# A change to a kernel

A Trainium2 kernel in raw Bass. Each change is traced through the code before it is run; then its result is given, and at the end why.

## The inputs

From the reference program:

~~~python
D_MODEL = 1024
BATCH = 1
SEQ = 1024
DEPTH = 2
GRID_W = 64
N_HEADS = 16
HEAD_DIM = D_MODEL // N_HEADS
NA_ROWS = 8
NA_COLS = 16
NA_QCOLS = NA_COLS
NA_KCOLS = 2 * NA_COLS
GQA_KV_HEADS = 4
GQA_GROUP = N_HEADS // GQA_KV_HEADS
Q_BLOCK = 128
ROPE_THETA = 10000.0
ROPE_PAIRS = HEAD_DIM // 4
N_GROUPS = 4
EXPERTS_PER_GROUP = 8
N_EXPERTS = N_GROUPS * EXPERTS_PER_GROUP
TOP_K = 2
D_EXPERT = D_MODEL // 2
MOE_BLOCK = 128
N_MIXERS = 2
N_NA_LAYERS = (DEPTH + 1) // 2
N_GQA_LAYERS = DEPTH // 2
DEEPNORM_ALPHA = (2 * DEPTH) ** 0.25
DEEPNORM_BETA = (8 * DEPTH) ** -0.25
ADA_INIT = 0.2
LN_EPS = 1e-5
RMS_EPS = 1e-6
DEPTH_2 = 1
CHUNK = 64
MLA_WIDTH = D_MODEL // 2
MLA_V_DIM = 64
MLA_HEADS = MLA_WIDTH // MLA_V_DIM
MLA_QK_NOPE = 64
MLA_QK_ROPE = 32
MLA_Q_RANK = D_MODEL // 4
MLA_KV_RANK = D_MODEL // 8
GDN_WIDTH = D_MODEL // 4
GDN_HEAD_DIM = 64
GDN_HEADS = GDN_WIDTH // GDN_HEAD_DIM
GDN_CONV = 4
POOL_WIDTH = D_MODEL - MLA_WIDTH - GDN_WIDTH
POOL_GROUPS = 4
def setup_inputs(seed=0):
    out = dict(first_inputs(seed))
    for name, value in second_inputs(seed + 1).items():
        if name != "x":
            out[name + "_2"] = value
    return out
def setup_inputs(seed=0):
    import zlib
    import numpy as np
    out = dict(_drawn_inputs(seed))
    spreads = {}
    factors = {'ada_b': 3.514,
     'na_rpb': 5.571,
     'gqa_q_norm': 8.0,
     'gqa_k_norm': 8.0,
     'moe_b_group': 5.332,
     'moe_b_expert': 4.68,
     'mla_q_norm_2': 8.0,
     'mla_kv_norm_2': 7.638,
     'gdn_a_log_2': 3.067,
     'gdn_out_norm_2': 19.689,
     'pool_scale_2': 10.57,
     'router_b_group_2': 28.07,
     'router_b_expert_2': 6.434}
    for name, (base, spread) in spreads.items():
        noise = np.random.default_rng([zlib.crc32(name.encode()), seed]).standard_normal(out[name].shape)
        drawn = base * np.exp(spread * noise) if base else spread * noise
        out[name] = __import__('jax').numpy.asarray(drawn.astype(out[name].dtype))
    for name, factor in factors.items():
        out[name] = (out[name] * factor).astype(out[name].dtype)
    return out
~~~

## The kernel

This version passes the check below. Parts that the changes do not touch are left out, as marked.

~~~python
import math
from contextlib import ExitStack
import numpy as np
import concourse.bass as bass
from concourse import mybir
P = 128
F32 = mybir.dt.float32
I32 = mybir.dt.int32
U32 = mybir.dt.uint32
ALU = mybir.AluOpType
ACT = mybir.ActivationFunctionType
AX = mybir.AxisListType
ds = bass.ds
S = 1024
D = 1024
TILES = S // P
GRID_W = 64
HEAD = 64
# ... lines 19 to 36 left out
    def sb(self, name, shape, dt=F32):
        return self.stack.enter_context(self.nc.sbuf_tensor(f"{self.name}_{name}", shape, dt))
    def ps(self, name, shape, dt=F32):
        return self.stack.enter_context(self.nc.psum_tensor(f"{self.name}_{name}", shape, dt))
    def sem(self, name):
        self.sems.append(self.nc.alloc_semaphore(f"{self.name}_{name}"))
        return self.sems[-1]
    def credit(self, pool, sems, source):
        spare = self.sb("spare", [1, 16])
        for sem in sems:
# ... lines 47 to 60 left out
    for _ in range(count):
# ... lines 62 to 75 left out
def pair_attention(nc, name, qT, kT, v, oT, ident, ahead, *, heads, kv_heads):
    PAIRS, SHARE = heads // 2, heads // kv_heads
    UNITS = PAIRS * TILES
    TURN = 3
    natural = oT.rearrange("p j (r g c) -> p j g r c", g=TILES, c=GRID_W // TILES)
    with Stage(nc, name) as st:
# ... lines 82 to 99 left out
        with st.block() as block:
            @block.sync
            def _(sp):
                for dst, row in ahead:
                    sp.dma_start(dst, row).then_inc(ahead_in, 16)
                sp.wait_ge(ahead_in, 16 * len(ahead))
            @block.tensor
            def _(pe):
# ... lines 108 to 113 left out
                def score(n):
                    j, t = n // TILES, n % TILES
                    for c in range(2):
                        for h in range(2):
                            half = slice(h * HEAD, (h + 1) * HEAD)
# ... lines 119 to 158 left out
            def _(dve):
# ... lines 160 to 163 left out
                def inverse(n):
                    dve.wait_ge(p_ready, 2 * n + 2)
                    dve.reciprocal(inv[:, n % 2], total[:, n % 2].unsqueeze(2).to_broadcast([P, 2, HEAD])).then_inc(r_ready, 1)
# ... lines 167 to 184 left out
            def _(act):
# ... lines 186 to 195 left out
                    copy(inv_rows[:, :], out[:, P:2 * P]).then_inc(rb_done, 1)
                exponentials(0)
                for n in range(UNITS):
                    if n + 1 < UNITS:
                        exponentials(n + 1)
                    evacuate_probs(act, n, 1, copy)
                    if n:
                        spread(n - 1)
# ... lines 204 to 210 stand in the diff
    wv = w.rearrange("(c p) n -> p c n", p=P)
# ... lines 212 to 232 stand in the diff
        mm_done, mm_cp = st.sem("mm_done"), [st.sem(f"mm_cp{e}") for e in range(2)]
        row_added, stored = st.sem("row_added"), [st.sem(f"stored{j}") for j in range(2)]
        zeroed, cleared, spread = st.sem("zeroed"), st.sem("cleared"), st.sem("spread")
        mw = v.rearrange("p (s a) n -> p s (a n)", s=RING)
        def quarter_of(q):
# ... lines 238 to 245 stand in the diff
            @block.sync
            def _(sp):
                def load_step(s):
                    q, k = s // KC + 1, s % KC
                    weights, bias, _, _ = quarter_of(q)
# ... lines 251 to 257 stand in the diff
                def load_weights(c):
# ... lines 259 to 271 stand in the diff
                for s in range(RING, STEPS):
                    if s in (18, 34, 50):
                        load_weights(2 + (18, 34, 50).index(s))
                    load_step(s)
                load_weights(5)
                for tile, src in keep["loads"]:
                    sp.dma_start(tile, src).then_inc(kept_in, 16)
                sp.wait_ge(kept_in, 16 * len(keep["loads"]))
            @block.gpsimd
            def _(pool):
                pool.memset(ones[:, :], 1.0).then_inc(ones_set, 1)
                pool.memset(zero[:, :], 0.0).then_inc(zeroed, 1)
                pool.wait_ge(zeroed, 1)
                pool.wait_ge(mm_done, 1)
# ... lines 286 to 291 left out
                    pool.dma_start(spread_table[8 * r:8 * r + 8, :, :], table[:, :, 15 - r:31 - r, :].rearrange("c h r k -> c h (r k)")).then_inc(spread, 16)
                for q in range(1, QUARTERS):
                    dst = quarter_of(q)[3]
                    pool.wait_ge(row_added, q)
                    pool.dma_start(dst, row[0:P:32, q % 2]).then_inc(stored[q % 2], 16)
                pool.wait_ge(spread, 16 * 24)
                for j in range(2):
# ... lines 299 to 317 stand in the diff
                        pe.wait_ge(row_added, q - 1)
                    for g in range(4):
                        last = pe.matmul(mp[32 * g:32 * g + 32, :], ones[:, :], total[:, q % 2, g * CW:(g + 1) * CW], start=True, stop=True)
                    last.then_inc(row_done, 1)
# ... lines 322 to 353 stand in the diff
                if c < 4:
                    i, half = place_of(n)
                    dst = (qT if c < 2 else kT)[:, c % 2 * 4 + i, half * 512:(half + 1) * 512]
                else:
# ... lines 358 to 392 stand in the diff
                    dve.wait_ge(mw_in[s % RING], 16 * (s // RING + 1))
                    if k == 0:
                        if q >= 3:
                            dve.wait_ge(row_done, q - 2)
                        dve.tensor_scalar(total[:, q % 2], mw[:, s % RING], by, None, ALU.mult).then_inc(weighed, 1)
                    else:
                        dve.wait_ge(weighed, s)
                        dve.scalar_tensor_tensor(total[:, q % 2], mw[:, s % RING], by, total[:, q % 2], ALU.mult, ALU.add).then_inc(weighed, 1)
                def add_row(q):
# ... lines 402 to 405 left out
                    dve.tensor_tensor(row[:, q % 2], mp[:, :], brow[:, q % 2], ALU.add).then_inc(row_added, 1)
                dve.wait_ge(act_done, 1)
                for n in range(ITEMS):
                    if n % 2 == 0:
                        evacuate_item(dve, n, dve.tensor_copy, lambda o, i: dve.tensor_scalar(o, i, -HEAD ** -0.5, None, ALU.mult))
                    if n % 4 == 2 and 1 <= n // 4 < QUARTERS:
# ... lines 412 to 415 left out
def neighbour_pairs(nc, name, a, spread_table, qT, kT, v, flat, ident, raw, w_out, ahead):
    H, PAIRS = 16, 8
    UNITS = PAIRS * TILES
    HALO = 3 * P
    with Stage(nc, name) as st:
# ... lines 421 to 430 left out
        m_in, built, ahead_in = st.sem("m_in"), st.sem("built"), st.sem("ahead_in")
# ... lines 432 to 439 left out
        with st.block() as block:
            @block.sync
            def _(sp):
                sp.dma_start(mask[:, :, :], a["na_masks"]).then_inc(m_in, 16)
# ... lines 444 to 446 left out
                for dst, row in ahead:
                    sp.dma_start(dst, row).then_inc(ahead_in, 16)
                for j in range(PAIRS):
                    sp.wait_ge(s_ready, 2 * TILES * (j + 1))
                    sp.dma_start(kT[:, j], w_out[j * P:(j + 1) * P, :]).then_inc(ahead_in, 16)
                sp.wait_ge(ahead_in, 16 * (len(ahead) + PAIRS))
            @block.gpsimd
            def _(pool):
                pool.wait_ge(m_in, 16)
# ... lines 456 to 462 left out
            def _(pe):
                def score(n):
# ... lines 465 to 468 left out
                    for h in range(2):
                        half = slice(h * HEAD, (h + 1) * HEAD)
# ... lines 471 to 510 left out
            def _(dve):
# ... lines 512 to 522 left out
                def inverse(n):
                    dve.wait_ge(p_ready, 2 * n + 2)
                    dve.reciprocal(inv[:, n % 2], total[:, n % 2].unsqueeze(2).to_broadcast([P, 2, HEAD])).then_inc(r_ready, 1)
                def scaled_out(n):
                    j, g, s = n // TILES, n % TILES, n % 2
                    dve.wait_ge(rb_done, n + 1)
                    dve.tensor_tensor(qT[:, j, g * P:(g + 1) * P], out[s][:, 0:P], inv_rows[:, s], ALU.mult).then_inc(o_done, 1)
# ... lines 530 to 567 left out
def last_norm(nc, name, x, given, alpha, x_out, pairs, gates, ident):
    HALF, DEEP = D // 2, 4
    with Stage(nc, name) as st:
        each = st.sb("each", [P, 2, TILES, P])
        g, b = given
        xt, first, second = (st.sb(n, [P, TILES, D]) for n in ("xt", "first", "second"))
# ... lines 574 to 577 left out
        x_in, y_in, o_st = ([st.sem(f"{n}{t}") for t in range(TILES)] for n in ("x_in", "y_in", "o_st"))
        scaled, y_done, z_done, summed, mean_done, warmed = (
            st.sem(n) for n in ("scaled", "y_done", "z_done", "summed", "mean_done", "warmed"))
        squared, eps_added, inv_done, root_done, centred, o_done = (
            st.sem(n) for n in ("squared", "eps_added", "inv_done", "root_done", "centred", "o_done"))
        with st.block() as block:
            @block.sync
            def _(sp):
                for t in range(TILES):
                    for k, dst in enumerate((first, second)):
                        sp.dma_start(dst[:, t], pairs[k * S + t * P:k * S + (t + 1) * P, :]).then_inc(y_in[t], 16)
                    sp.dma_start(xt[:, t], x[t * P:(t + 1) * P, :]).then_inc(x_in[t], 16)
# ... lines 590 to 600 left out
            def _(pe):
                pe.wait_ge(scaled, 1)
# ... lines 603 to 612 left out
            def _(act):
                act.activation(warm[:, :], ident[:, 0:1], ACT.Sqrt).then_inc(warmed, 1)
                def add_up(t):
                    act.wait_ge(z_done, t + 1)
                    if t > 0:
                        act.wait_ge(summed, t)
                    act.activation(spare[:, 0], z[:, t % DEEP], ACT.Copy, accum_out=total[:, t:t + 1]).then_inc(summed, 1)
# ... lines 620 to 635 left out
            def _(dve):
                def combine(t):
# ... lines 638 to 641 left out
                    dve.wait_ge(x_in[t], 16)
# ... lines 643 to 659 left out
                dve.tensor_tensor(each[:, :, :, :].rearrange("p k t q -> p (k t) q"), ident[:, :].unsqueeze(1).to_broadcast([P, 2 * TILES, P]),
                                  gates[:, :, :].rearrange("p k t -> p (k t)").unsqueeze(2).to_broadcast([P, 2 * TILES, P]), ALU.mult).then_inc(scaled, 1)
# ... lines 662 to 670 left out
def norm_qkv(nc, name, x, given, alpha, x_out, pairs, gates, w, q_gain, k_gain, a, qT, kT, v, scale):
    KC, HALF, TURN, HQ, HK = D // P, D // 2, 2, 16, 4
    NH = HQ + HK
    W, QKW = w.shape[1], NH * HEAD
    GROUPS = W // 512
    FILLS = 5
    out_rows = x_out.rearrange("(r g c) n -> g r c n", g=TILES, c=GRID_W // TILES)
    with Stage(nc, name) as st:
        ident = a["kept_ident"]
        wt = st.sb("wt", [P, KC, W])
# ... lines 681 to 685 left out
        hT = st.sb("hT", [P, 2, KC, P])
        qk, turned_qk, sq, out = st.sb("qk", [P, 2, QKW]), st.sb("turned_qk", [P, QKW]), st.sb("sq", [P, QKW]), st.sb("out", [P, D + 2 * HK * HEAD])
        gain, cos, sin = st.sb("gain", [P, 2, HEAD]), st.sb("cos", [P, 2, TILES, HEAD]), st.sb("sin", [P, 2, TILES, HEAD])
        ms, iv, rn = (st.sb(n, [P, NH]) for n in ("ms", "iv", "rn"))
        acc = [st.ps(f"acc{j}", [P, GROUPS, 512]) for j in range(2)]
        turn = [st.ps(f"turn{j}", [P, 512]) for j in range(TURN)]
        warmed, t_in, tables, shaping = (st.sem(n) for n in ("warmed", "t_in", "tables", "shaping"))
        w_in = [st.sem(f"w_in{c}") for c in range(GROUPS)]
        x_in, y_in, x_st = ([st.sem(f"{n}{j}") for j in range(2)] for n in ("x_in", "y_in", "x_st"))
        lifted, nv, rt, sd, h_ready, x_ready = (st.sem(n) for n in ("lifted", "nv", "rt", "sd", "h_ready", "x_ready"))
        turned, evac, mm_done, qkv_cp, squared = (st.sem(n) for n in ("turned", "evac", "mm_done", "qkv_cp", "squared"))
# ... lines 697 to 706 left out
        with st.block() as block:
            @block.sync
            def _(sp):
                for j in range(2):
                    sp.dma_start(xt[:, j], x[j * P:(j + 1) * P, :]).then_inc(x_in[j], 16)
                    for k, dst in enumerate((z, y2)):
                        sp.dma_start(dst[:, j], pairs[k * S + j * P:k * S + (j + 1) * P, :]).then_inc(y_in[j], 16)
                for c in range(GROUPS):
                    sp.dma_start(wt[:, :, c * 512:(c + 1) * 512], w.rearrange("(c p) n -> p c n", p=P)[:, :, c * 512:(c + 1) * 512]).then_inc(w_in[c], 16)
                for dst, src in ((cos[:, 0], rows(a["cos_grid"])), (sin[:, 0], rows(a["sin_grid"])),
                                 (gain[:, 0], q_gain.partition_broadcast(P)), (gain[:, 1], k_gain.partition_broadcast(P))):
                    sp.dma_start(dst, src).then_inc(t_in, 16)
                for t in range(TILES):
                    sp.wait_ge(x_ready, t + 1)
                    sp.dma_start(out_rows[t], y2[:, t % 2]).then_inc(x_st[t % 2], 16)
                    if t + 2 < TILES:
                        sp.wait_ge(turned, fills["h", t, 1] + 1)
                        sp.dma_start(xt[:, t % 2], x[(t + 2) * P:(t + 3) * P, :]).then_inc(x_in[t % 2], 16)
# ... lines 725 to 727 left out
            def _(pool):
                for t in range(2, TILES):
                    pool.wait_ge(x_ready, t - 1)
                    pool.wait_ge(x_st[t % 2], 16 * (t // 2))
                    for k, dst in enumerate((z, y2)):
                        pool.dma_start(dst[:, t % 2], pairs[k * S + t * P:k * S + (t + 1) * P, :]).then_inc(later_in[t % 2], 16)
            @block.tensor
            def _(pe):
# ... lines 736 to 742 left out
                def turn_h(t):
                    pe.wait_ge(h_ready, t + 1)
# ... lines 745 to 750 left out
                def project(t, c):
                    if t == 0:
                        pe.wait_ge(w_in[c], 16)
# ... lines 754 to 757 left out
                    last.then_inc(mm_done, 1)
# ... lines 759 to 773 left out
            def _(act):
                copy = lambda o, i: act.activation(o, i, ACT.Copy)
                def lift(t):
                    act.wait_ge(x_in[t % 2], 16 * (t // 2 + 1))
                    act.activation(xt[:, t % 2], xt[:, t % 2], ACT.Copy, scale=alpha).then_inc(lifted, 1)
# ... lines 779 to 781 left out
                def spread_h(t):
                    for n in range(2):
                        f = fills["h", t, n]
                        act.wait_ge(turned, f + 1)
                        copy(hT[:, t % 2, 4 * n:4 * n + 4], turn[f % TURN][:, :].rearrange("p (k s) -> p k s", k=4)).then_inc(evac, 1)
                def spread_qk(t):
                    cols = slice(t * P, (t + 1) * P)
                    for n in range(3):
                        f = fills["qk", t, n]
                        act.wait_ge(turned, f + 1)
                        src = turn[f % TURN][:, :].rearrange("p (k s) -> p k s", k=4)
# ... lines 793 to 901 left out
def norm_mix(nc, name, x, given, alpha, x_out, pairs, gates, room, w, q_gain, kv_gain, w_uq, w_ukv, a, padded, qT, kT, v, scale):
    KC, HALF, TURN, MH, DK = D // P, D // 2, 2, 8, 96
    RQ, RKV, RR = 256, 128, 32
    LAT = RQ + RKV + RR
    W = w.shape[1]
    COLS = ((0, LAT), (LAT, LAT + 512), (LAT + 512, LAT + 1024), (LAT + 1024, W))
    GROUPS, UPS = len(COLS), 5
    proj = padded[GDN_TAPS - 1:, :]
    with Stage(nc, name) as st:
        ident = a["kept_ident"]
        wt = st.sb("wt", [P, KC, W])
# ... lines 913 to 918 left out
        hT = st.sb("hT", [P, 2, KC, P])
# ... lines 920 to 923 left out
        ms, iv, rn, krt = st.sb("ms", [P, 2]), st.sb("iv", [P, 2]), st.sb("rn", [P, 2]), st.sb("krt", [P, RR])
        zero = st.sb("zero", [GDN_TAPS - 1, 3 * GDN_W])
        acc = [st.ps(f"acc{c}", [P, 512]) for c in range(GROUPS)]
# ... lines 927 to 929 left out
        w_in = [st.sem(f"w_in{c}") for c in range(GROUPS)]
        x_in, y_in, x_st, v_st = ([st.sem(f"{n}{j}") for j in range(2)] for n in ("x_in", "y_in", "x_st", "v_st"))
        lifted, nv, rt, sd, h_ready, x_ready = (st.sem(n) for n in ("lifted", "nv", "rt", "sd", "h_ready", "x_ready"))
        turned, evac, mm_done, pr_cp, lat_cp, summed = (st.sem(n) for n in ("turned", "evac", "mm_done", "pr_cp", "lat_cp", "summed"))
        lv, lat_root, lat_ready, up_done, up_cp, qv, q_ready = (st.sem(n) for n in ("lv", "lat_root", "lat_ready", "up_done", "up_cp", "qv", "q_ready"))
        pr_st, zeroed, z_st, blank = st.sem("pr_st"), st.sem("zeroed"), st.sem("z_st"), st.sem("blank")
        half = lambda u, f: u[..., f * (RR // 2):(f + 1) * (RR // 2)]
# ... lines 937 to 1203 left out
def latent_attention(nc, name, qT, kT, v_dram, ident, ahead, *, heads, dk, taps, shifted):
    PAIRS = heads // 2
    UNITS = PAIRS * TILES
    TURN = 3
    first, fills = [], 0
# ... lines 1209 to 1369 left out
def norm_loads(given, wr, mod, part, ln_g, ln_b, mod_next, part_next, w_router):
    row = lambda v, n: v[0, n * D:(n + 1) * D].partition_broadcast(P)
    sources = row(mod, part), ln_g.partition_broadcast(P), ln_b.partition_broadcast(P), row(mod_next, part_next), row(mod_next, part_next + 1)
    return list(zip(given, sources)) + [(wr, w_router.rearrange("(c p) n -> p c n", p=P))]
def out_norm(nc, name, wt, wr, given, x, alpha, x_out, h_out, keep, srcT, place=lambda k: k, room=None):
    KC, HALF, TURN = D // P, D // 2, 3
    R = wr.shape[2]
    gate, g, b, shift, scale = given
    with Stage(nc, name) as st:
# ... lines 1379 to 1382 left out
        hT = st.sb("hT", [P, 2, KC, P]) if room is None else room[:, 0:2, :].rearrange("p j (k s) -> p j k s", k=KC)
        acc = [st.ps(f"acc{j}", [P, D]) for j in range(2)]
        turn = [st.ps(f"turn{j}", [P, 512]) for j in range(TURN)]
        lp = st.ps("lp", [P, 512])
        x_in = [st.sem(f"x_in{j}") for j in range(2)]
        turned, evac, mm_done, l_done, l_cp = (st.sem(n) for n in ("turned", "evac", "mm_done", "l_done", "l_cp"))
        ones_added, z_done, dv, rt, x_ready, h_ready = (st.sem(n) for n in ("ones_added", "z_done", "dv", "rt", "x_ready", "h_ready"))
# ... lines 1390 to 1501 left out
HALF_P = P // 2
# ... lines 1503 to 1514 left out
        pair = [(i, [(2 * i, 0, HALF_P), (2 * i + 1, HALF_P, HALF_P)]) for i in range(pairs)]
# ... lines 1516 to 1522 left out
        first, last = {}, {}
        for n, (_, parts) in enumerate(self.blocks):
# ... lines 1525 to 1534 left out
        free, uses, before = [-1] * slots, [0] * slots, [None] * slots
# ... lines 1536 to 1545 left out
SMALL, GROUP = 16, 3
def mixture(nc, name, keep, bt, constants, h, wg, wu, wd, pairs, layer, row_table, gate_row, ahead, layout):
    F = wg.shape[-1]
    KC, FC = D // P, F // P
    UNIT = KC * F
    RING, SPILL_BLOCKS, TURNS = layout.slots, layout.spill, layout.spill // GROUP
    G, E, T, X = N_GROUPS, PER_GROUP, TILES, N_EXPERTS
# ... lines 1553 to 1555 left out
    place_of, N, LISTED = layout.place, layout.N, layout.listed
# ... lines 1557 to 1561 left out
    DEEP = 4 if layout.joint else 3
    ident, cst, raw, tok_id = (keep[n] for n in ("ident", "cst", "raw", "tok_id"))
    with Stage(nc, name) as st:
        sb = st.sb
        x, xT = sb("x", [P, DEEP, D]), sb("xT", [P, 2, KC, P])
# ... lines 1567 to 1577 left out
        sel, le, le2 = listed("sel", [P, T, G, E]), listed("le", [P, T, E]), listed("le2", [P, T, E])
        first, best = listed("first", [P, T, E]), [in_hid(f"best{k}", [P, T]) for k in range(2)]
# ... lines 1580 to 1582 left out
        both, upto, sums = listed("both", [P, T, X]), listed("upto", [P, T, X]), in_hid("sums", [P, X])
# ... lines 1584 to 1593 left out
        pl, ps, turns = sb("pl", [1, X], U32), sb("ps", [1, SPILL_BLOCKS], U32), sb("turns", [1, 1], U32)
        tri, ones, across = listed("tri", [P, P]), listed("ones", [P, P]), in_sg("across", [P, P])
# ... lines 1596 to 1608 left out
        x_in, stored = [st.sem(f"x_in{j}") for j in range(DEEP)], [st.sem(f"stored{j}") for j in range(2)]
        w_in = [st.sem(f"w_in{j}") for j in range(RING)]
# ... lines 1611 to 1618 left out
        half = [slice(0, 4), slice(4, 8)]
# ... lines 1620 to 1624 left out
        col = lambda v, n: v.unsqueeze(2).to_broadcast([P, T, n])
# ... lines 1626 to 1641 left out
        at = {}
# ... lines 1643 to 1672 left out
                    step(dve.tensor_tensor(both[:, :, :].rearrange("p t (g e) -> p t g e", g=G), chosen, by_group(first[:, :, :]), ALU.mult), "both")
# ... lines 1674 to 2080 left out
GDN_TAPS = 4
GDN_HELD = {"early": [11776], "z": [TILES, GDN_W], "square": [6, P], "small": [8, 64], "ab": [TILES, 2 * GDN_H], "al": [GDN_H], "dtb": [GDN_H], "og": [64]}
def pool_mix(nc, name, proj, first, a, w, scale, mixT, ahead):
    G, C = w.shape[0], w.shape[1]
    W = G * C
    with Stage(nc, name) as st:
        p = st.sb("p", [P, TILES, W])
        band = st.sb("band", [P, 3, G, P])
        wt, sc = st.sb("wt", [C, G, C]), st.sb("sc", [P, G // 2])
        dT = st.sb("dT", [C, 2, G, P])
        dps = [st.ps(f"dps{j}", [P, 512]) for j in range(2)]
        mps = [st.ps(f"mps{j}", [P, 512]) for j in range(2)]
        l_in, d_done, cp, m_done, scaled, ahead_in = (st.sem(n) for n in ("l_in", "d_done", "cp", "m_done", "scaled", "ahead_in"))
# ... lines 2094 to 2137 left out
def gdn_loads(held, padded, first, first_ab, first_z, conv_w, a_log, dt_bias, out_gain, a):
    W, H = GDN_W, GDN_H
# ... lines 2140 to 2143 left out
    for s in range(GDN_TAPS):
        loads.append((early[:, 6144 + s * 3 * W:6144 + (s + 1) * 3 * W], conv_w[s].partition_broadcast(P)))
        for t in range(2):
            at = (t * GDN_TAPS + s) * 3 * W
            loads.append((early[:, at:at + 3 * W], padded[t * P + s:(t + 1) * P + s, first:first + 3 * W]))
    return loads
def gdn_views(held, flat):
    W = GDN_W
# ... lines 2152 to 2154 left out
    acc = early[:, 9216:9216 + 6 * W].rearrange("p (j n) -> p j n", j=2)
    homes = [flat[:, t * 3 * W:(t + 1) * 3 * W] for t in range(5)] + [acc[:, 0], acc[:, 1], xt[:, 1, 0]]
    return xt, cw, homes
def gdn(nc, name, padded, first, a, mixT, room, flat_room, held, past_keys):
    H, W = GDN_H, GDN_W
    HALF = TILES // 2
    LEVELS = 6
    N = 2 * TILES
    C = 64
    with Stage(nc, name) as st:
        sb = st.sb
# ... lines 2166 to 2178 left out
        kT = keys[:, 4096:6144].rearrange("p (n w) -> p n w", w=P)
# ... lines 2180 to 2185 left out
        dec, at = sb("dec", [P, TILES * H, C]), past_keys[:, 6:8, :].rearrange("p h (n w) -> p (h n) w", w=C)
# ... lines 2187 to 2195 left out
        ms, inv, rn = (spot(2 * n, 2) for n in range(3))
        ms2, inv2, rn2 = (spot(n, 1) for n in range(6, 9))
        ps = st.ps("ps", [P, 8, 512])
        su_v, su_a, su_p, dec_ready, gl_ready, z_ready = (st.sem(n) for n in ("su_v", "su_a", "su_p", "dec_ready", "gl_ready", "z_ready"))
        silu_done, squared, summed = (st.sem(n) for n in ("silu_done", "squared", "summed"))
        inv_ready, rn_ready, normed, kb_ready, scaled = (st.sem(n) for n in ("inv_ready", "rn_ready", "normed", "kb_ready", "scaled"))
        turned, turns_copied, atqk_done, at_ready, qk_ready = (st.sem(n) for n in ("turned", "turns_copied", "atqk_done", "at_ready", "qk_ready"))
        pair = lambda n: [st.sem(f"{n}{f}") for f in range(2)]
# ... lines 2204 to 2217 left out
        items = lambda f: slice(16 * f, 16 * f + 16)
        by_head = lambda v: v.rearrange("p (t h) w -> p t h w", h=H)
        half = lambda c: slice(c * C, (c + 1) * C)
# ... lines 2221 to 2225 left out
        with st.block() as block:
            @block.vector
            def _(dve):
# ... lines 2229 to 2247 left out
                def last_decay():
                    dve.wait_ge(su_a, 7)
                    for c in range(2):
                        for hp in range(2):
                            part = glx[half(hp), c].rearrange("p (t g h) -> p t g h", t=TILES, g=2)[:, :, :, hp]
# ... lines 2253 to 2264 left out
                def scale_keys(f):
# ... lines 2266 to 2273 left out
                    dve.tensor_tensor(by_head(VR[:, it, 0:C]), v_, per_head(beta, f), ALU.mult).then_inc(scaled, 1)
                    if f == 0:
                        negative_keys()
                    dve.tensor_tensor(by_head(VR[:, it, C:2 * C]), k_, per_head(nbe, f), ALU.mult).then_inc(scaled, 1)
                def scale_rest(f):
                    t, it = slice(HALF * f, HALF * f + HALF), items(f)
                    q_, k_ = (heads(qkv[:, t, n * W:(n + 1) * W]) for n in range(2))
                    dve.tensor_tensor(heads(qd[:, t]), q_, per_head(eg, f), ALU.mult).then_inc(scaled, 1)
                    dve.tensor_tensor(by_head(KQ[:, it, 0:C]), k_, per_head(kdf, f), ALU.mult).then_inc(scaled, 1)
                def decayed(f):
# ... lines 2284 to 2287 left out
                    dve.tensor_tensor(at[:, it], banks(0, 4, P)[:, :, 0:C], dec[:, it], ALU.mult).then_inc(at_ready, 1)
                    dve.tensor_tensor(KQ[:, it, C:2 * C], banks(0, 4, P)[:, :, C:2 * C], dec[:, it], ALU.mult).then_inc(qk_ready, 1)
                def level_input(lv, f):
                    it = items(f)
                    dve.tensor_tensor(e[lv % 2][:, it], at[:, it], each(masks[:, lv], 16), ALU.mult).then_inc(e_ready[f], 1)
# ... lines 2293 to 2369 left out
            def _(act):
# ... lines 2371 to 2392 left out
                def copy_turns(f):
                    n = 4 * HALF * f
                    act.wait_ge(turned, f + 1)
                    for m in range(2):
                        k0 = 8 * f + 4 * m
                        act.activation(kT[:, k0:k0 + 4].rearrange("p n w -> p (n w)"), ps[:, 3 * m], ACT.Copy).then_inc(turns_copied, 1)
                        act.activation(KQT[:, 2 * k0:2 * k0 + 8, 0:C], banks(3 * m + 1, 1, C), ACT.Copy).then_inc(turns_copied, 1)
                        act.activation(KQT[:, 2 * k0:2 * k0 + 8, C:2 * C], banks(3 * m + 2, 1, C), ACT.Copy).then_inc(turns_copied, 1)
                def silu(t):
                    act.activation(qkv[:, t], homes[t], ACT.Silu).then_inc(silu_done, 1)
# ... lines 2403 to 2414 left out
                act.activation(z[:, :, :], z[:, :, :], ACT.Silu).then_inc(z_ready, 1)
                act.wait_ge(z_ready, 1)
                for lv in range(1, LEVELS):
                    for f in range(2):
                        act.wait_ge(t_done[f], lv + 1)
                        act.activation(tt[:, items(f)], banks(T_BANK[f], 2, C), ACT.Copy).then_inc(tt_ready[f], 1)
# ... lines 2421 to 2455 left out
            def _(pe):
# ... lines 2457 to 2529 left out
                pe.wait_ge(scaled, 8)
# ... lines 2531 to 2537 left out
                for f in range(2):
                    pe.wait_ge(uw_v[f], 2)
                    pe.wait_ge(uw_a[f], 2)
                    for slot in range(4):
                        if slot >= 2:
                            pe.wait_ge(mq_slot, 4 * f + slot - 1)
                        for g in range(2):
                            tiles = [(c, hp, HALF * f + (slot + 2 * c) % 4, 2 * g + hp) for hp in range(2) for c in range(2)]
                            for c, hp, t, h in tiles:
                                col = (2 * c + g) * P
                                pe.matmul(ps[half(hp), t, col:col + P], UW[half(c), 4 * t + h, C:2 * C], KQ[half(c), 4 * t + h], start=True, stop=False)
                            for c, hp, t, h in tiles:
                                col = (2 * c + g) * P
# ... lines 2551 to 2624 left out
def rope_tables():
    f32 = np.float32
    t = np.arange(S)
    half = HEAD // 4
# ... lines 2629 to 2635 left out
    return {"cos_grid": np.cos(grid2).reshape(S, HEAD)[order], "sin_grid": (np.sin(grid2) * sign[None, None, :, None]).reshape(S, HEAD)[order],
            "cos_line": np.cos(line2).reshape(S, 2 * half), "sin_line": (np.sin(line2) * sign[None, :, None]).reshape(S, 2 * half)}
def gdn_tables():
    j, i = np.arange(P)[:, None], np.arange(P)[None, :]
    same = j // 64 == i // 64
    square = [same & (j <= i), j == i // 64 * 64 + 63, same, -1.0 * (j == i), (j == 63) & (i == i), (j == 127) & (i == i)]
    j, i = np.arange(P)[:, None] % 64, np.arange(64)[None, :]
    levels = [(j // (2 * s) == i // (2 * s)) & (j // s % 2 == 0) & (i // s % 2 == 1) for s in (1, 2, 4, 8, 16, 32)]
    small = [j == i, np.where(i < j, NEG, 0.0)] + levels
    return {"gdn_square": np.stack(square, axis=1).astype(np.float32), "gdn_small": np.stack(small, axis=1).astype(np.float32)}
def pool_bands():
    out = np.zeros((P, 3, 4, P), np.float32)
    s, t = np.arange(P)[:, None], np.arange(P)[None, :]
    for g, win in enumerate((2, 4, 8, 16)):
# ... lines 2650 to 2652 left out
        out[:, 2, g] = inside / np.minimum(t + 1, win) - (s == t)
    return out
def column_order():
    return np.arange(S).reshape(S // GRID_W, TILES, GRID_W // TILES).transpose(1, 0, 2).reshape(-1)
def window_masks():
    p, d, r, c = np.ix_(np.arange(P), np.arange(3), np.arange(16), np.arange(8))
    start = np.clip(p // 8 - 4, 0, 8)
    row = (r >= start) & (r < start + 8)
    step = 8 * (d - 1) + c - p % 8
    inner, edge = row & (step >= -8) & (step < 8), row & (step == step)
    return np.stack([np.where(m, 0.0, -NEG).reshape(P, -1) for m in (inner, edge)], axis=1).astype(np.float32)
def host_constants():
    f32 = np.float32
    part = np.arange(P)
    moe = [np.arange(N_GROUPS, 0, -1), np.arange(PER_GROUP, 0, -1), P * np.arange(TILES), np.arange(N_EXPERTS)]
    moe = [np.tile(np.concatenate(moe), (P, 1)), part[:, None], part[:, None] + P * np.arange(TILES)[None, :] - UNUSED_ROW]
    for tops in range(2):
        layout = Layout(tops, 18)
        moe += [np.pad(np.array(v), (0, P - N_EXPERTS))[:, None] for v in (layout.start, layout.cap, layout.stair)]
    moe += [part[:, None] + P * np.arange(TILES)[None, :] - UNUSED_ROW + k * S for k in range(2)]
# ... lines 2673 to 2679 stand in the diff
        "moe_const": moe.astype(f32),
        "across": np.tile(part, (P, 1)).astype(f32),
        **rope_tables(),
        **gdn_tables(),
        "pool_band": pool_bands(),
        "tok_id": np.stack([part[:, None] + P * np.arange(TILES)[None, :] + k * S for k in range(2)], axis=1).astype(np.uint32),
    }
def build(nc, a, out):
# ... lines 2688 to 2693 left out
def stages(nc, a, out, keep):
# ... lines 2695 to 2702 left out
    keep["loads"] = [(tile[:, :], src) for tile, src in keep["loads"]]
    lasting = keep["flat"].rearrange("p (a b) -> p a b", b=P)
    behind = [keep["flat"][:, n * D:(n + 1) * D] for n in range(1, 5)]
    for number, bias in enumerate((a["b_router"][0], a["b_router"][1], a["b_router_2"][0])):
# ... lines 2707 to 2709 left out
    with nc.sbuf_tensor("q0T", [P, D // P, S], F32) as q0T:
        with nc.sbuf_tensor("k0T", [P, D // P, S], F32) as k0T, nc.sbuf_tensor("v0", [P, TILES, D], F32) as v0:
            front(nc, "front", a, a["na_w_qkv"][0],
                  [(a["ada_w"][0], a["ada_b"][0:1], 0, mod0), (a["ada_w"][1], a["ada_b"][1:2], 0, mod1), (a["w_mod_2"][0], a["b_mod_2"][0:1], 1, mod2)],
# ... lines 2714 to 2742 left out
    RQ, RKV, RR, MH, NOPE = 256, 128, 32, 8, 64
# ... lines 2744 to 2752 left out
    with nc.sbuf_tensor("mixT", [P, D // P, S], F32) as mixT:
        with nc.sbuf_tensor("k2", [P, MH, S], F32) as k2:
# ... lines 2755 to 2757 left out
            with ExitStack() as around:
                past_values = Room(keep["flat"][:, 4096:])
                held = {n: past_values.take([P] + GDN_HELD[n]) for n in ("square", "small", "ab", "og")}
                held.update({n: around.enter_context(nc.sbuf_tensor(f"gdn_{n}", [P] + shape, F32)) for n, shape in GDN_HELD.items() if n not in held})
# ... lines 2762 to 2769 left out
                     norm_loads(given, wr, mod2, 2, a["ln1_g_2"][0], a["ln1_b_2"][0], mod2, 3, a["w_router_2"][0]))
            out_norm(nc, "n4", w2, wr, given, x4, alpha_2, x5, h5, keep, mixT, place=lambda k: 2 * k if k < 4 else 2 * k - 7)
    moe("m2", 2, h5, a["moe_w_gate_2"], a["moe_w_up_2"], a["moe_w_down_2"], 0, mod_row(mod2, 5), (a["ln2_g_2"][0], a["ln2_b_2"][0]), tops=1)
    last_norm(nc, "n5", x5, behind[0:2], alpha_2, out[0], shared["pairs"], keep["gates"], keep["ident"])
def kernel(**inputs):
    import concourse.bacc as bacc
    from concourse.bass_utils import run_bass_kernel_spmd
    nc = bacc.Bacc("TRN2", target_bir_lowering=False, num_devices=1)
# ... lines 2778 to 2784 stand in the diff
    inputs["w_router_2"] = np.concatenate([inputs["router_w_group_2"], inputs["router_w_expert_2"]], axis=-1)
    inputs["b_router_2"] = np.concatenate([inputs["router_b_group_2"], inputs["router_b_expert_2"]], axis=-1)
    for name, value in {**inputs, **host_constants()}.items():
        value = np.ascontiguousarray(value)
        arrays["in_" + name] = value
        aps[name] = nc.dram_tensor("in_" + name, value.shape, mybir.dt.from_np(value.dtype), kind="ExternalInput").ap()
    out = nc.dram_tensor("out_0", (1, S, D), F32, kind="ExternalOutput").ap()
    build(nc, aps, out)
    r = run_bass_kernel_spmd(nc, [arrays], core_ids=[0])
    return r.results[0]["out_0"]
~~~

## The check

Each version is built for the chip and then run in the instruction-level simulator with its race detector on. The run must end, and the outputs must be finite and agree with the reference within bounds. A version can fail by a data race, a semaphore race, a deadlock, NaN or inf, wrong values, a read of memory that it has not written, or a refusal by the build. The simulator fills memory that was never written with NaN and refuses most reads of bytes that still belong to an earlier tile. The race detector takes semaphore waits and drains, with what follows from them, as order. Queue order serves between TensorE's matmuls and transposes, except in the row-tile case below; on another engine it does not order a compute instruction's write after an earlier compute instruction's read, whatever the distance. It also counts as data races, when nothing orders them, two engines on one PSUM bank and 32-partition quadrant, reads included; two matmuls from different row tiles of one tiling mode into one bank and quadrant; and two Pool instructions in which different Q7 cores both read or both write the same 16 partitions, the cores being counted from each operand's start partition. A wait on an engine's compute instruction covers its earlier compute instructions. Most reads of SBUF or PSUM bytes last written under another tensor's name are refused, padding included.

## Change 1, to the kernel above

~~~diff
--- before.py
+++ after.py
@@ -204,7 +204,7 @@
                     evacuate_probs(act, n, 3, copy)
                 spread(UNITS - 1)
 def front(nc, name, a, w, mods, table, spread_table, keep, qT, kT, v):
-    KC, CW, QW, FIRST, RING = D // P, 512, 2048, 4, 4
+    KC, CW, QW, RING, BANKS = D // P, 512, 2048, 4, 4
     QUARTERS = len(mods) * (6 * D // QW)
     STEPS, ITEMS = KC * (QUARTERS - 1), 48
     H, R, C = a["na_rpb"].shape[1:]
@@ -212,21 +212,23 @@
     xT = a["x_turned"].rearrange("(c p) s -> p c s", p=P)
     flat_table = table.rearrange("c h r k -> (c h r k)").rearrange("(p n) -> p n", p=P)
     with Stage(nc, name) as st:
-        sel, ones = st.sb("sel", [P, 4]), st.sb("ones", [P, 32])
-        ccol, cact = st.sb("ccol", [P, 2, KC]), st.sb("cact", [P, 2, KC])
-        bcol, col = st.sb("bcol", [P, 2 * KC]), st.sb("col", [P, 2 * KC])
+        first_cols, ones = st.sb("first_cols", [P, 4 * KC + 1]), st.sb("ones", [P, 32])
+        ccol = first_cols[:, 0:2 * KC].rearrange("p (n c) -> p n c", n=2)
+        bcol, sel = first_cols[:, 2 * KC:4 * KC], first_cols[:, 4 * KC:]
+        cact, col = st.sb("cact", [P, 2, KC]), st.sb("col", [P, 2 * KC])
         brow = st.sb("brow", [P, 2, CW])
-        part, row = st.sb("part", [P, CW]), st.sb("row", [P, 2, CW])
+        part, row = st.sb("part", [P, 2, 2 * P]), st.sb("row", [P, 2, CW])
         hT = st.sb("hT", [P, KC, S])
         wt = st.sb("wt", [P, 2, KC, CW])
         total = Room(keep["flat"]).take([P, 2, QW])
         zero = st.sb("zero", [P, flat_table.shape[1]])
-        acc = [st.ps(f"acc{e}", [P, 512]) for e in range(4)]
-        mp, ms = st.ps("mp", [P, 512]), st.ps("ms", [P, 512])
-        s_in, c_in, b_in, act_done, ones_set = (st.sem(n) for n in ("s_in", "c_in", "b_in", "act_done", "ones_set"))
-        x_in = [st.sem(f"x_in{j}") for j in range(2)]
+        acc = [st.ps(f"acc{e}", [P, 512]) for e in range(BANKS)]
+        mps, ms = [st.ps(f"mp{e}", [P, 512]) for e in range(2)], [st.ps(f"ms{e}", [P, 512]) for e in range(2)]
+        mp = mps[0]
+        c_in, act_done, ones_set, lifted = (st.sem(n) for n in ("c_in", "act_done", "ones_set", "lifted"))
+        m_in, x_in, w0_in = ([st.sem(f"{n}{k}") for k in range(KC)] for n in ("m_in", "x_in", "w0_in"))
+        x1_in = st.sem("x1_in")
         w_in = [st.sem(f"w_in{j}") for j in range(2)]
-        first_in = [st.sem(f"first_in{j}") for j in range(FIRST)]
         mw_in, brow_in = [st.sem(f"mw_in{j}") for j in range(RING)], [st.sem(f"brow_in{j}") for j in range(2)]
         part_done, part_cp, sum_done, cols_done, h_ready = (st.sem(n) for n in ("part_done", "part_cp", "sum_done", "cols_done", "h_ready"))
         weighed, row_done, kept_in = st.sem("weighed"), st.sem("row_done"), st.sem("kept_in")
@@ -238,8 +240,8 @@
             weights, bias, which, dst = mods[q // 3]
             cols = slice(q % 3 * QW, (q % 3 + 1) * QW)
             return weights.rearrange("(p c) n -> p c n", c=KC)[:, :, cols], bias[0, cols], which, dst[0, cols].rearrange("(g n) -> g n", g=4)
-        def first_buffer(m):
-            return (qT, kT)[m // 2][:, 4 * (m % 2):4 * (m % 2) + 4].rearrange("p a n -> p (a n)").rearrange("p (i n) -> p i n", i=2)
+        def first_buffer(k):
+            return (qT, kT)[k // 4][:, 2 * (k % 4):2 * (k % 4) + 2].rearrange("p a n -> p (a n)").rearrange("p (c n) -> p c n", c=KC)
         def place_of(n):
             return n % 4, n % 8 // 4
         with st.block() as block:
@@ -251,7 +253,7 @@
                     if s >= RING:
                         sp.wait_ge(weighed, s - RING + 1)
                     sp.dma_start(mw[:, s % RING], weights[:, k, :]).then_inc(mw_in[s % RING], 16)
-                    if k == 0:
+                    if k == 3:
                         if q >= 3:
                             sp.wait_ge(row_added, q - 2)
                         sp.dma_start(brow[:, q % 2], bias.rearrange("(g n) -> g n", g=4).unsqueeze(1).to_broadcast([4, 32, CW])).then_inc(brow_in[q % 2], 16)
@@ -259,13 +261,12 @@
                     if c >= 2:
                         sp.wait_ge(mm_done, 8 * (c - 1))
                     sp.dma_start(wt[:, c % 2], wv[:, :, c * CW:(c + 1) * CW]).then_inc(w_in[c % 2], 16)
-                first = quarter_of(0)[0]
-                for m in range(FIRST):
-                    sp.dma_start(first_buffer(m), first[:, 2 * m:2 * m + 2, :]).then_inc(first_in[m], 16)
-                sp.dma_start(sel[:, :], a["mod_sel"]).then_inc(s_in, 16)
-                sp.dma_start(hT[:, :, 0:512], xT[:, :, 0:512]).then_inc(x_in[0], 16)
-                load_weights(0)
-                sp.dma_start(hT[:, :, 512:S], xT[:, :, 512:S]).then_inc(x_in[1], 16)
+                sp.dma_start(first_cols[:, :], a["first_cols"]).then_inc(c_in, 16)
+                for k in range(KC):
+                    sp.dma_start(first_buffer(k), a["first_mod"][:, k]).then_inc(m_in[k], 16)
+                    sp.dma_start(hT[:, k, 0:512], xT[:, k, 0:512]).then_inc(x_in[k], 16)
+                    sp.dma_start(wt[:, 0, k], wv[:, k, 0:CW]).then_inc(w0_in[k], 16)
+                sp.dma_start(hT[:, :, 512:S], xT[:, :, 512:S]).then_inc(x1_in, 16)
                 for s in range(RING):
                     load_step(s)
                 load_weights(1)
@@ -299,19 +300,29 @@
                     pool.wait_ge(stored[j], 16 * ((QUARTERS - 1) // 2))
             @block.tensor
             def _(pe):
-                def partial(m):
-                    pe.wait_ge(first_in[m], 16)
-                    for n in range(2):
-                        k = 2 * m + n
-                        for g in range(4):
-                            last = pe.matmul(mp[32 * g:32 * g + 32, :], cact[:, 0, k:k + 1].to_broadcast([P, 32]),
-                                             first_buffer(m)[:, n, g * CW:(g + 1) * CW], start=k == 0, stop=k == KC - 1)
+                def partial(k):
+                    pe.wait_ge(m_in[k], 16)
+                    if k >= 2:
+                        pe.wait_ge(part_cp, k - 1)
+                    for c in range(KC):
+                        g = c // 2
+                        last = pe.matmul(mps[k % 2][32 * g:32 * g + 32, 0:2 * P], cact[:, 0, c:c + 1].to_broadcast([P, 32]),
+                                         first_buffer(k)[:, c], start=c % 2 == 0, stop=c % 2 == 1)
                     last.then_inc(part_done, 1)
-                def columns():
-                    pe.wait_ge(part_cp, 1)
-                    for i in range(4):
-                        last = pe.matmul(ms[:, 4 * i:4 * i + 4], part[:, i * P:(i + 1) * P], sel[:, :], start=True, stop=True)
+                def columns(k):
+                    pe.wait_ge(part_cp, k + 1)
+                    if k >= 2:
+                        pe.wait_ge(cols_done, k - 1)
+                    for i in range(2):
+                        last = pe.matmul(ms[k % 2][:, i:i + 1], part[:, k % 2, i * P:(i + 1) * P], sel, start=True, stop=True)
                     last.then_inc(sum_done, 1)
+                def by_channels(k, items):
+                    pe.wait_ge(w0_in[k], 16)
+                    pe.wait_ge(h_ready, k + 1)
+                    for n in items:
+                        last = pe.matmul(acc[n][:, :], wt[:, 0, k, n * P:(n + 1) * P], hT[:, k, 0:512], start=k == 0, stop=k == KC - 1)
+                        if k == KC - 1:
+                            last.then_inc(mm_done, 1)
                 def add_up(q):
                     pe.wait_ge(weighed, KC * q)
                     if q >= 2:
@@ -322,32 +333,40 @@
                 def item(n):
                     c = n // 8
                     if n % 8 == 0:
-                        pe.wait_ge(w_in[c % 2], 16 * (c // 2 + 1))
-                    if n >= 4:
-                        pe.wait_ge(mm_cp[n % 2], (n - 4) // 2 + 1)
+                        pe.wait_ge(w_in[c % 2], 16 * ((c + 1) // 2))
+                    pe.wait_ge(mm_cp[n % 2], (n - BANKS) // 2 + 1)
                     for k in range(KC):
                         if c < 4:
                             i, half = place_of(n)
                             if c == 0 and i == 0:
-                                pe.wait_ge(h_ready, KC * half + k + 1)
-                            last = pe.matmul(acc[n % 4][:, :], wt[:, c % 2, k, i * P:(i + 1) * P], hT[:, k, half * 512:(half + 1) * 512],
+                                pe.wait_ge(h_ready, KC + k + 1)
+                            last = pe.matmul(acc[n % BANKS][:, :], wt[:, c % 2, k, i * P:(i + 1) * P], hT[:, k, half * 512:(half + 1) * 512],
                                              start=k == 0, stop=k == KC - 1)
                         else:
                             t = n % 8
-                            last = pe.matmul(acc[n % 4][:, :], hT[:, k, t * P:(t + 1) * P], wt[:, c % 2, k], start=k == 0, stop=k == KC - 1)
+                            last = pe.matmul(acc[n % BANKS][:, :], hT[:, k, t * P:(t + 1) * P], wt[:, c % 2, k], start=k == 0, stop=k == KC - 1)
                     last.then_inc(mm_done, 1)
+                pe.wait_ge(ones_set, 1)
+                for _ in range(3):
+                    pe.matmul(acc[0][0:32, :].rearrange("p (m n) -> p m n", n=32), ones[:, :], ones[:, :].unsqueeze(1).to_broadcast([P, 16, 32]),
+                              start=True, stop=True)
                 pe.wait_ge(act_done, 1)
-                for m in range(FIRST):
-                    partial(m)
-                pe.wait_ge(s_in, 16)
-                columns()
-                pe.wait_ge(ones_set, 1)
-                for n in range(ITEMS):
+                partial(0)
+                columns(0)
+                partial(1)
+                columns(1)
+                for k in range(KC):
+                    by_channels(k, range(0, 2))
+                    if k + 2 < KC:
+                        partial(k + 2)
+                    by_channels(k, range(2, BANKS))
+                    if k + 2 < KC:
+                        columns(k + 2)
+                after = {max(4 * q + 1, 3 * q + 4): q for q in range(1, QUARTERS)}
+                for n in range(BANKS, ITEMS):
                     item(n)
-                    if n % 4 == 1 and n > 4:
-                        q = n // 4
-                        if q < QUARTERS:
-                            add_up(q)
+                    if n in after:
+                        add_up(after[n])
             def evacuate_item(eng, n, copy, scaled):
                 c = n // 8
                 eng.wait_ge(mm_done, n + 1)
@@ -358,35 +377,39 @@
                     if n < 34:
                         eng.wait_ge(weighed, STEPS)
                     dst = v[:, n % 8, c % 2 * 512:(c % 2 + 1) * 512]
-                (scaled if c < 2 else copy)(dst, acc[n % 4][:, :]).then_inc(mm_cp[n % 2], 1)
+                (scaled if c < 2 else copy)(dst, acc[n % BANKS][:, :]).then_inc(mm_cp[n % 2], 1)
             @block.scalar
             def _(act):
                 copy = lambda o, i: act.activation(o, i, ACT.Copy)
-                for n, src in enumerate((a["c"], a["c_2"])):
-                    act.dma_start(ccol[:, n], src.rearrange("a (p c) -> (a p) c", c=KC)).then_inc(c_in, 16)
-                act.dma_start(bcol[:, :], a["ada_b_cols"]).then_inc(b_in, 16)
-                act.wait_ge(c_in, 32)
-                act.activation(cact[:, :, :], ccol[:, :, :], ACT.Silu).then_inc(act_done, 1)
-                act.wait_ge(part_done, FIRST)
-                copy(part[:, :], mp[:, :]).then_inc(part_cp, 1)
+                act.wait_ge(c_in, 16)
+                act.activation(cact[:, :, :], ccol, ACT.Silu).then_inc(act_done, 1)
+                for k in range(KC):
+                    act.wait_ge(part_done, k + 1)
+                    if k >= 2:
+                        act.wait_ge(sum_done, k - 1)
+                    copy(part[:, k % 2], mps[k % 2][:, 0:2 * P]).then_inc(part_cp, 1)
                 for n in range(ITEMS):
                     if n % 2:
                         evacuate_item(act, n, copy, lambda o, i: act.activation(o, i, ACT.Copy, scale=-HEAD ** -0.5))
             @block.vector
             def _(dve):
-                dve.wait_ge(b_in, 16)
-                dve.wait_ge(sum_done, 1)
-                dve.tensor_tensor(col[:, :], ms[:, 0:2 * KC], bcol[:, :], ALU.add).then_inc(cols_done, 1)
-                dve.wait_ge(cols_done, 1)
-                scales = col[:, :].rearrange("p (i g) -> p i g", g=4)[:, :, 2:4]
-                dve.tensor_scalar(scales, scales, 1.0, None, ALU.add).then_inc(cols_done, 1)
-                dve.wait_ge(cols_done, 2)
-                for half in range(2):
-                    dve.wait_ge(x_in[half], 16)
-                    for k in range(KC):
-                        at = k % 4 * 4 + k // 4
-                        part_of = hT[:, k, half * 512:(half + 1) * 512]
-                        dve.tensor_scalar(part_of, part_of, col[:, at + 2:at + 3], col[:, at:at + 1], ALU.mult, ALU.add).then_inc(h_ready, 1)
+                def move(k, half):
+                    part_of = hT[:, k, half * 512:(half + 1) * 512]
+                    dve.tensor_scalar(part_of, part_of, col[:, 2 * k + 1:2 * k + 2], col[:, 2 * k:2 * k + 1], ALU.mult, ALU.add).then_inc(h_ready, 1)
+                dve.wait_ge(c_in, 16)
+                lifts = bcol.rearrange("p (k i) -> p k i", i=2)[:, :, 1]
+                dve.tensor_scalar(lifts, lifts, 1.0, None, ALU.add).then_inc(lifted, 1)
+                dve.wait_ge(lifted, 1)
+                for k in range(KC):
+                    pair = slice(2 * k, 2 * k + 2)
+                    dve.wait_ge(sum_done, k + 1)
+                    dve.tensor_tensor(col[:, pair], ms[k % 2][:, 0:2], bcol[:, pair], ALU.add).then_inc(cols_done, 1)
+                    dve.wait_ge(x_in[k], 16)
+                    dve.wait_ge(cols_done, k + 1)
+                    move(k, 0)
+                dve.wait_ge(x1_in, 16)
+                for k in range(KC):
+                    move(k, 1)
                 def weigh(s):
                     q, k = s // KC + 1, s % KC
                     by = cact[:, quarter_of(q)[2], k:k + 1]
@@ -2673,7 +2696,6 @@
     moe = np.concatenate(moe, axis=1)
     return {
         "ident": np.eye(P, dtype=f32),
-        "mod_sel": (part[:, None] == 32 * np.arange(4)[None, :]).astype(f32),
         "na_masks": window_masks(),
         "ones": np.ones((P, P), f32),
         "tri": (part[:, None] < part[None, :]).astype(f32),
@@ -2778,7 +2800,10 @@
     arrays, aps = {}, {}
     inputs["x"] = inputs["x"][:, column_order()]
     inputs["x_turned"] = inputs["x"][0].T
-    inputs["ada_b_cols"] = inputs["ada_b"][0, 0:2 * D].reshape(4, 4, P).transpose(2, 1, 0).reshape(P, 16)
+    first_bias = inputs["ada_b"][0, 0:2 * D].reshape(2, D // P, P).transpose(2, 1, 0).reshape(P, 2 * D // P)
+    every_32nd = (np.arange(P)[:, None] % 32 == 0).astype(np.float32)
+    inputs["first_cols"] = np.concatenate([inputs["c"][0].reshape(P, D // P), inputs["c_2"][0].reshape(P, D // P), first_bias, every_32nd], axis=1)
+    inputs["first_mod"] = inputs["ada_w"][0, :, 0:2 * D].reshape(P, D // P, 2, D // P, P).transpose(0, 3, 1, 2, 4).reshape(P, D // P, D // P, 2 * P)
     inputs["pool_scale_cols"] = inputs["pool_scale_2"].reshape(2, P).T
     inputs["w_router"] = np.concatenate([inputs["moe_w_group"], inputs["moe_w_expert"]], axis=-1)
     inputs["b_router"] = np.concatenate([inputs["moe_b_group"], inputs["moe_b_expert"]], axis=-1)
~~~

### Trace

1. Hunks in order.
- Constants: `FIRST` goes, `BANKS` = 4 arrives.
- Allocations: `first_cols` [P, 33] holds `ccol`, `bcol` and `sel`; `part` becomes [P, 2, 256]; PSUM gets `mps` x2 and `ms` x2, `mp = mps[0]`; semaphores `m_in`, `x_in`, `w0_in` x8, plus `x1_in` and `lifted`.
- `first_buffer(k)`: eight buffers [P, 8, 256] in `qT`/`kT`.
- SP: `brow` load moves from `k == 3` instead of 0; per-chunk loads replace `load_weights(0)`.
- PE: `partial`, `columns`, `by_channels`, a warm-up, changed `item` waits, `after` for `add_up`.
- ACT: eight copies. DVE: per-chunk columns and `move`.
- Host: `mod_sel` and `ada_b_cols` go; `first_cols` and `first_mod` arrive.

2. Host layout. `first_cols` concatenates 8 + 8 + 16 + 1 = 33 columns, and `4 * KC + 1` = 33. `ccol[p, n, c]` is element 8p + c of `c` or `c_2`, as in the old DMA pattern "a (p c)". The bias reshape (2, 8, 128), transposed (2, 1, 0), gives column 2k + i for channel 128k + p, with i = 0 shift and i = 1 scale. `first_mod` reshapes rows to (p, c) and columns to (i, k, q), and transposes to (p, k, c, i, q); slice `[:, k]` is [P, 8, 256], shift in 0:128 and scale in 128:256. The old code took scale from `at + 2`, meaning column groups 2 and 3, the second 1024 columns. The order agrees.

3. Is the column arithmetic right? `partial(k)` takes c = 0..7 with g = c // 2. Each 32-partition strip of `mps[k % 2]` sums c = 2g (start) and 2g + 1 (stop). A start clears `has_written` for that bank and only the quadrants written, as the Trainium skill's PSUM page states, so strip g = 1 does not disturb strip 0. All 128 partitions of 0:256 are then written. `columns` multiplies `part[:, k % 2, i * P:(i + 1) * P]` by `sel`, 1 at partitions 0, 32, 64, 96: the four strips sum into [128, 1]. The two starts in one `ms` bank accumulate nothing, so the second clearing bits costs no data.

4. Are double-buffered banks reused safely?
- `partial(2)` waits `part_cp` >= 1, so copy 0 has left `mps[0]`; `partial(7)` waits 6, covering copy 5.
- ACT copy 2 waits `sum_done` >= 1, so `columns(0)` has read `part[:, 0]`; copy 7 waits 6.
- `columns(2)` waits `cols_done` >= 1, DVE's read of `ms[0]`; `columns(7)` waits 6.
- DVE k waits `sum_done` k + 1 before reading `ms[k % 2]`; the next writer of that bank is `columns(k + 2)`, held as above.
So no engine meets another on one bank. Later `add_up(1)` writes `mps[0]`, last read by copy 6; PE has passed `part_cp` >= 8 in `columns(7)`.

5. Does this chain stall? PE: warm-up waits `ones_set` from Pool's first memset, which nothing precedes. `columns(0)` needs copy 0, needing `part_done` 1. `by_channels(0)` needs `h_ready` 1, which needs `sum_done` 1, `x_in[0]` and `lifted`. `columns(2)` needs `part_cp` 3 (ACT then needs `sum_done` 1) and `cols_done` 1. For k = 5 the calls are `partial(7)` and `columns(7)`; `by_channels(7)` needs `h_ready` 8, needing `sum_done` 8. Every need points backwards. SP issues all these loads, `x1_in` included, before its first wait.

6. First bytes. `c_in` gets one DMA of 16; ACT and DVE wait for it, and PE inherits it through `act_done` before reading `sel`. DVE's in-place `lifts` writes columns 17, 19, ..., 31; ACT reads 0:16 and PE reads 32, disjoint. `lifted` is waited before `bcol` is read back. `col` pair k is read by `move` after `cols_done` k + 1, and no later write returns to that pair. `weigh` reads `cact` behind the kept `dve.wait_ge(act_done, 1)`.

7. Main product. `by_channels` uses `wt[:, 0, k, n * P:...]` with `hT[:, k, 0:512]` into `acc[n]`, and `place_of(n)` = (n, 0) for n = 0..3, the same result. The four open groups sit in four banks, interleaved with `mps` and `ms` writes in others. At k = 7 `mm_done` rises 1, 2, 3, 4 in item order. The warm-up writes 32 x 512 into `acc[0]` rows 0:32 with finite ones; the k = 0 start over all four quadrants overwrites it. Its moving operand [P, 16, 32] has 512 columns, one bank.

8. `item` from n = 4: `mm_cp[0]` >= 1, item 0 evacuated; n = 7 needs `mm_cp[1]` >= 2, items 1 and 3. n = 4 waits `h_ready` 9..16, raised by `move(k, 1)` after `x1_in`; items 5 to 7 follow in PE order. Does `w_in[0]` count correctly without `load_weights(0)`? c = 1 wants `w_in[1]` 16; c = 2 wants 16 * (3 // 2) = 16 on `w_in[0]`, load 2's only increment so far; c = 3 wants 32 on `w_in[1]`; c = 4 wants 32; c = 5 wants 48 on `w_in[1]`. All match. Load 2 overwrites `wt[:, 0]` behind `mm_done` 8, which covers `by_channels` and items 4 to 7.

9. Could evacuation hit a `first_buffer` in `qT` still being read? The first evacuation waits `mm_done` 1, an increment at k = 7, after `partial(7)` on PE. Closed by `eng.wait_ge(mm_done, n + 1)`.

10. `add_up` schedule: QUARTERS = 9. The keys are 7, 10, 13, 17, 21, 25, 29, 33 for q = 1..8, all distinct; formerly 5, 9, 13 and on. DVE turns to a quarter at n = 4q + 2, so 6, 10, 14; its lines 412-415 are left out. Suppose DVE blocks there on row 1 at n = 6, items 0, 2, 4 and 6 evacuated: PE's items up to 7 need only 0 and 2 from it, so `add_up(1)` is reached. At n = 10, item 10 needs items up to 6 evacuated, so `add_up(2)` is reached. `weigh(24)` needs `row_done` 2; nothing printed puts that before n = 6.

11. `brow` at k = 3: q = 1 at s = 3, q = 3 at s = 19 behind `row_added` 1. Does `add_up` of that quarter come before the load? `add_up(3)` needs `weighed` 24, hence load 23, past s = 19. `row_added` 1 depends on loads 0 to 11 only, all before s = 19. The wait still guards slot q % 2, and the increment counts are unchanged. No cycle.

12. Space and legality. PSUM: 4 + 2 + 2 = 8 banks of 2 KiB, exactly all of 16 KiB. SBUF hardly grows: `part` stays 512 columns. Matmul operands are SBUF fp32 with PSUM output; each `tensor_tensor` has one PSUM input. Removed names `first_in`, `s_in` and `b_in` have no printed users left.

13. Weighing: no fault stands. The riskiest new access is PE's rewrite of `ms[k % 2]` beside DVE's read, closed by `pe.wait_ge(cols_done, k - 1)`. The remaining doubt is the full PSUM and the unseen DVE lines under the moved `add_up`. The forecast is a pass.

Verdict before the run: it passes the check (chance of passing: 90 in 100).

### Result

The version passed the check. It also gave the right result on a Trainium2 chip.

## Why change 1 passed

A near version failed with a data race:

~~~text
PsumBankConflict: PSUM bank conflict (core 0): PE WRITE(front_ms) and the earlier DVE READ(front_ms) both use PSUM bank 7, partitions 0-31, and nothing orders them: the earlier instruction is DVE instruction #2 and engine PE is only synchronized with DVE instructions through #0.
Prior Instruction I-1015 : DVE TensorTensor wait:S[front_sum_done]>=1 out=[dt.float32@front_col_set:[[16, 128], [1, 2]]] in=[dt.float32@front_ms_set:[[512, 128], [1, 2]], dt.float32@front_first_cols_set+16:[[33, 128], [1, 2]]] op=AluOpType.add  update:S[front_cols_done]++1
[cut]
~~~

From that version to this one (the hunks that bear on the fault; 4 others are left out):

~~~diff
--- before.py
+++ after.py
@@ -205,6 +205,5 @@
                 spread(UNITS - 1)
 def front(nc, name, a, w, mods, table, spread_table, keep, qT, kT, v):
-    KC, CW, QW, RING, BANKS = D // P, 512, 2048, 4, 6
-    OUTER = BANKS
+    KC, CW, QW, RING, BANKS = D // P, 512, 2048, 4, 4
     QUARTERS = len(mods) * (6 * D // QW)
     STEPS, ITEMS = KC * (QUARTERS - 1), 48
@@ -225,7 +224,9 @@
         zero = st.sb("zero", [P, flat_table.shape[1]])
         acc = [st.ps(f"acc{e}", [P, 512]) for e in range(BANKS)]
-        mp, ms = st.ps("mp", [P, 512]), st.ps("ms", [P, 512])
+        mps, ms = [st.ps(f"mp{e}", [P, 512]) for e in range(2)], [st.ps(f"ms{e}", [P, 512]) for e in range(2)]
+        mp = mps[0]
         c_in, act_done, ones_set, lifted = (st.sem(n) for n in ("c_in", "act_done", "ones_set", "lifted"))
         m_in, x_in, w0_in = ([st.sem(f"{n}{k}") for k in range(KC)] for n in ("m_in", "x_in", "w0_in"))
+        x1_in = st.sem("x1_in")
         w_in = [st.sem(f"w_in{j}") for j in range(2)]
         mw_in, brow_in = [st.sem(f"mw_in{j}") for j in range(RING)], [st.sem(f"brow_in{j}") for j in range(2)]
@@ -305,19 +307,19 @@
                     for c in range(KC):
                         g = c // 2
-                        last = pe.matmul(mp[32 * g:32 * g + 32, k % 2 * 2 * P:(k % 2 + 1) * 2 * P], cact[:, 0, c:c + 1].to_broadcast([P, 32]),
+                        last = pe.matmul(mps[k % 2][32 * g:32 * g + 32, 0:2 * P], cact[:, 0, c:c + 1].to_broadcast([P, 32]),
                                          first_buffer(k)[:, c], start=c % 2 == 0, stop=c % 2 == 1)
                     last.then_inc(part_done, 1)
                 def columns(k):
                     pe.wait_ge(part_cp, k + 1)
+                    if k >= 2:
+                        pe.wait_ge(cols_done, k - 1)
                     for i in range(2):
-                        last = pe.matmul(ms[:, 2 * k + i:2 * k + i + 1], part[:, k % 2, i * P:(i + 1) * P], sel, start=True, stop=True)
+                        last = pe.matmul(ms[k % 2][:, i:i + 1], part[:, k % 2, i * P:(i + 1) * P], sel, start=True, stop=True)
                     last.then_inc(sum_done, 1)
                 def by_channels(k, items):
                     pe.wait_ge(w0_in[k], 16)
+                    pe.wait_ge(h_ready, k + 1)
                     for n in items:
-                        i, half = place_of(n)
-                        pe.wait_ge(h_ready, 2 * k + half + 1)
-                        last = pe.matmul(acc[n][:, :], wt[:, 0, k, i * P:(i + 1) * P], hT[:, k, half * 512:(half + 1) * 512],
-                                         start=k == 0, stop=k == KC - 1)
+                        last = pe.matmul(acc[n][:, :], wt[:, 0, k, n * P:(n + 1) * P], hT[:, k, 0:512], start=k == 0, stop=k == KC - 1)
                         if k == KC - 1:
                             last.then_inc(mm_done, 1)
@@ -384,5 +388,5 @@
                     if k >= 2:
                         act.wait_ge(sum_done, k - 1)
-                    copy(part[:, k % 2], mp[:, k % 2 * 2 * P:(k % 2 + 1) * 2 * P]).then_inc(part_cp, 1)
+                    copy(part[:, k % 2], mps[k % 2][:, 0:2 * P]).then_inc(part_cp, 1)
                 for n in range(ITEMS):
                     if n % 2:
@@ -397,10 +404,11 @@
                     pair = slice(2 * k, 2 * k + 2)
                     dve.wait_ge(sum_done, k + 1)
-                    dve.tensor_tensor(col[:, pair], ms[:, pair], bcol[:, pair], ALU.add).then_inc(cols_done, 1)
+                    dve.tensor_tensor(col[:, pair], ms[k % 2][:, 0:2], bcol[:, pair], ALU.add).then_inc(cols_done, 1)
                     dve.wait_ge(x_in[k], 16)
                     dve.wait_ge(cols_done, k + 1)
-                    for half in range(2):
-                        part_of = hT[:, k, half * 512:(half + 1) * 512]
-                        dve.tensor_scalar(part_of, part_of, col[:, 2 * k + 1:2 * k + 2], col[:, 2 * k:2 * k + 1], ALU.mult, ALU.add).then_inc(h_ready, 1)
+                    move(k, 0)
+                dve.wait_ge(x1_in, 16)
+                for k in range(KC):
+                    move(k, 1)
                 def weigh(s):
                     q, k = s // KC + 1, s % KC
~~~

The change holds because PE never writes a PSUM bank that DVE may still be reading. The place most easily broken is the `ms` result of `columns(k)`. The rule comes from the PSUM skill page, and the message applies it: two engines may not use one bank and 32-partition quadrant together, disjoint columns included.

The near version had a single `ms`, with columns `2 * k + i` for each chunk, and `columns(k)` waited only for `part_cp`. The message shows DVE's `TensorTensor` reading `front_ms` columns 0 and 1 into `front_col`, so it is the k = 0 add. It conflicts with a PE write in bank 7. That write is likely `columns(1)`, since the PE instruction is not printed. Different columns did not help.

Here `ms[k % 2]` puts `columns(1)` in another bank. `columns(2)`, which returns to `ms[0]`, first meets `pe.wait_ge(cols_done, k - 1)`, value 1, raised by that same DVE add. `columns(7)` waits for 6, so adds 0 to 5 are done. The banks come from cutting `acc` from six to four: 4 + 2 + 2 = 8.

`mps` is split likewise: `partial(1)` writes a different bank from the one ACT's first copy reads, and `pe.wait_ge(part_cp, k - 1)` guards each reuse.

The trace in hindsight. The forecast was right. Step 4 decided it: it walked `mps`, `part` and `ms` through their two slots and closed `ms` on `cols_done`, which is the wait the near version lacked; step 13 named the same access as the riskiest. No conclusion of a step that bears on the result is false. Step 1 has a slip of wording: it says the `brow` load "moves from `k == 3` instead of 0", while the diff moves it from `k == 0` to `k == 3`, as step 11 has it. Step 10 rested partly on left-out DVE lines ("its lines 412-415 are left out") and argued the order of `add_up` from a supposed block at n = 6. The run settles that doubt: no deadlock arose with `after` at 7, 10, 13, 17, 21, 25, 29, 33. It also settles the doubt about a full PSUM of eight banks, and the chip result was right too.

To carry over. When a change makes one PSUM result arrive in chunks while another engine reads earlier chunks, check each write against each read by bank and quadrant, not by column: alternate banks and wait for the reader's semaphore before a bank is reused.
